# A change to a kernel

A Trainium2 kernel in Tile. Each change is traced through the code before it is run; then its result is given, and at the end why.

## The reference

~~~python
import jax, jax.numpy as jnp
from jax import lax
import numpy as np
D_MODEL = 1024
BATCH = 1
SEQ = 1024
DEPTH = 1
N_META = 16
HEAD_DIM = 64
ATTN_HEADS = (D_MODEL // 2) // HEAD_DIM
KV_HEADS = 2
GQA_GROUP = ATTN_HEADS // KV_HEADS
ATTN_WIDTH = ATTN_HEADS * HEAD_DIM
KV_WIDTH = KV_HEADS * HEAD_DIM
LRU_WIDTH = D_MODEL // 2
LRU_BLOCKS = 8
LRU_BLOCK = LRU_WIDTH // LRU_BLOCKS
LRU_C = 8.0
CONV_WIDTH = 4
WINDOW = 128
BLOCK = 128
PAD = BLOCK - N_META
MIX_WIDTH = ATTN_WIDTH + LRU_WIDTH
IN_WIDTH = ATTN_WIDTH + 2 * KV_WIDTH + 2 * LRU_WIDTH
D_FF = 4 * D_MODEL
EPS = 1e-6
NEG = -1e30
kernel_name = "hymba_griffin_swa_sink_hybrid"
def rmsnorm(x, g):
    xf = x.astype(jnp.float32)
    y = xf * lax.rsqrt(jnp.mean(xf * xf, axis=-1, keepdims=True) + EPS)
    return (y * g.astype(jnp.float32)).astype(x.dtype)
def causal_depthwise_conv(x, w, b):
    c = x.shape[-1]
    y = lax.conv_general_dilated(
        x, w[:, None, :].astype(x.dtype), window_strides=(1,),
        padding=[(CONV_WIDTH - 1, 0)],
        dimension_numbers=("NWC", "WIO", "NWC"), feature_group_count=c)
    return y + b.astype(x.dtype)
def rg_lru(x, w_a, b_a, w_x, b_x, lam):
    bsz, t, _ = x.shape
    xb = x.reshape(bsz, t, LRU_BLOCKS, LRU_BLOCK)
    gate_r = jnp.einsum("btnc,ncd->btnd", xb, w_a).reshape(bsz, t, LRU_WIDTH) + b_a
    gate_i = jnp.einsum("btnc,ncd->btnd", xb, w_x).reshape(bsz, t, LRU_WIDTH) + b_x
    r = jax.nn.sigmoid(gate_r.astype(jnp.float32))
    i = jax.nn.sigmoid(gate_i.astype(jnp.float32))
    log_a = -LRU_C * r * jax.nn.softplus(-lam.astype(jnp.float32))
    a = jnp.exp(log_a)
    mult = jnp.sqrt(-jnp.expm1(2.0 * log_a))
    u = mult * (i * x.astype(jnp.float32))
    def combine(left, right):
        a_l, b_l = left
        a_r, b_r = right
        return a_l * a_r, a_r * b_l + b_r
    _, h = lax.associative_scan(combine, (a, u), axis=1)
    return h
def sliding_window_attention_with_sinks(q, k, v, sinks):
    bsz, t, _, _ = q.shape
    pad_cfg = ((0, 0), (PAD, 0), (0, 0), (0, 0))
    qp, kp, vp = jnp.pad(q, pad_cfg), jnp.pad(k, pad_cfg), jnp.pad(v, pad_cfg)
    tp = t + PAD
    nb = tp // BLOCK
    qb = qp.reshape(bsz, nb, BLOCK, KV_HEADS, GQA_GROUP, HEAD_DIM)
    kb = kp.reshape(bsz, nb, BLOCK, KV_HEADS, HEAD_DIM)
    vb = vp.reshape(bsz, nb, BLOCK, KV_HEADS, HEAD_DIM)
    blk_pad = ((0, 0), (1, 0), (0, 0), (0, 0), (0, 0))
    kk = jnp.concatenate([jnp.pad(kb, blk_pad)[:, :-1], kb], axis=2)
    vv = jnp.concatenate([jnp.pad(vb, blk_pad)[:, :-1], vb], axis=2)
    scale = HEAD_DIM ** -0.5
    s = jnp.einsum("bnqkgd,bnskd->bnkgqs", qb, kk,
                   preferred_element_type=jnp.float32) * scale
    blk = jnp.arange(nb)[:, None] * BLOCK
    qpos = blk + jnp.arange(BLOCK)[None, :]
    kpos = blk - BLOCK + jnp.arange(2 * BLOCK)[None, :]
    diff = qpos[:, :, None] - kpos[:, None, :]
    valid = (diff >= 0) & (diff < WINDOW) & (kpos[:, None, :] >= PAD)
    s = jnp.where(valid[None, :, None, None], s, NEG)
    sink = sinks.astype(jnp.float32).reshape(1, 1, KV_HEADS, GQA_GROUP, 1, 1)
    m = jnp.maximum(jnp.max(s, axis=-1, keepdims=True), sink)
    p = jnp.exp(s - m)
    denom = jnp.sum(p, axis=-1, keepdims=True) + jnp.exp(sink - m)
    o = jnp.einsum("bnkgqs,bnskd->bnqkgd", (p / denom).astype(v.dtype), vv)
    return o.reshape(bsz, tp, ATTN_WIDTH)[:, PAD:]
def setup_inputs(seed: int = 0) -> dict:
    key = jax.random.key(seed)
    ks = jax.random.split(key, 20)
    f32 = jnp.float32
    def nrm(k, shape, scale):
        return jax.random.normal(k, shape, f32) * scale
    u = jax.random.uniform(ks[10], (DEPTH, LRU_WIDTH), f32, 0.9, 0.999)
    a0 = u ** (1.0 / LRU_C)
    lru_lambda = jnp.log(a0) - jnp.log1p(-a0)
    return {
        "x": nrm(ks[0], (BATCH, SEQ, D_MODEL), 1.0),
        "meta_tokens": nrm(ks[1], (N_META, D_MODEL), 1.0),
        "g_pre_mix": 1.0 + nrm(ks[2], (DEPTH, D_MODEL), 0.05),
        "w_in": nrm(ks[3], (DEPTH, D_MODEL, IN_WIDTH), D_MODEL ** -0.5),
        "conv_w": nrm(ks[4], (DEPTH, CONV_WIDTH, LRU_WIDTH), CONV_WIDTH ** -0.5),
        "conv_b": nrm(ks[5], (DEPTH, LRU_WIDTH), 0.01),
        "w_a": nrm(ks[6], (DEPTH, LRU_BLOCKS, LRU_BLOCK, LRU_BLOCK), LRU_BLOCK ** -0.5),
        "b_a": nrm(ks[7], (DEPTH, LRU_WIDTH), 0.01),
        "w_x": nrm(ks[8], (DEPTH, LRU_BLOCKS, LRU_BLOCK, LRU_BLOCK), LRU_BLOCK ** -0.5),
        "b_x": nrm(ks[9], (DEPTH, LRU_WIDTH), 0.01),
        "lru_lambda": lru_lambda,
        "attn_sinks": nrm(ks[11], (DEPTH, ATTN_HEADS), 0.5),
        "w_out": nrm(ks[12], (DEPTH, MIX_WIDTH, D_MODEL), MIX_WIDTH ** -0.5),
        "g_post_mix": 1.0 + nrm(ks[13], (DEPTH, D_MODEL), 0.05),
        "g_pre_ffn": 1.0 + nrm(ks[14], (DEPTH, D_MODEL), 0.05),
        "w_ff1": nrm(ks[15], (DEPTH, D_MODEL, D_FF), D_MODEL ** -0.5),
        "w_ff2": nrm(ks[16], (DEPTH, D_FF, D_MODEL), D_FF ** -0.5),
        "g_post_ffn": 1.0 + nrm(ks[17], (DEPTH, D_MODEL), 0.05),
    }
def reference(x, meta_tokens, g_pre_mix, w_in, conv_w, conv_b, w_a, b_a, w_x, b_x,
              lru_lambda, attn_sinks, w_out, g_post_mix, g_pre_ffn, w_ff1, w_ff2,
              g_post_ffn):
    bsz = x.shape[0]
    meta = jnp.broadcast_to(meta_tokens[None].astype(x.dtype), (bsz, N_META, D_MODEL))
    h = jnp.concatenate([meta, x], axis=1)
    t = h.shape[1]
    split_at = [ATTN_WIDTH, ATTN_WIDTH + KV_WIDTH, ATTN_WIDTH + 2 * KV_WIDTH,
                ATTN_WIDTH + 2 * KV_WIDTH + LRU_WIDTH]
    for l in range(DEPTH):
        u = rmsnorm(h, g_pre_mix[l])
        z = u @ w_in[l]
        q, k, v, xr, yr = jnp.split(z, split_at, axis=-1)
        attn = sliding_window_attention_with_sinks(
            q.reshape(bsz, t, ATTN_HEADS, HEAD_DIM),
            k.reshape(bsz, t, KV_HEADS, HEAD_DIM),
            v.reshape(bsz, t, KV_HEADS, HEAD_DIM),
            attn_sinks[l])
        xr = causal_depthwise_conv(xr, conv_w[l], conv_b[l])
        hr = rg_lru(xr, w_a[l], b_a[l], w_x[l], b_x[l], lru_lambda[l])
        rec = (jax.nn.gelu(yr.astype(jnp.float32)) * hr).astype(h.dtype)
        mix = jnp.concatenate([attn.astype(h.dtype), rec], axis=-1) @ w_out[l]
        h = h + rmsnorm(mix, g_post_mix[l])
        u = rmsnorm(h, g_pre_ffn[l])
        f = jnp.square(jax.nn.relu(u @ w_ff1[l])) @ w_ff2[l]
        h = h + rmsnorm(f, g_post_ffn[l])
    return h[:, N_META:]
_drawn_inputs = setup_inputs
def setup_inputs(seed=0):
    import zlib
    import numpy as np
    out = dict(_drawn_inputs(seed))
    spreads = {}
    factors = {'b_a': 33.567, 'b_x': 25.66, 'attn_sinks': 8.0}
    for name, (base, spread) in spreads.items():
        noise = np.random.default_rng([zlib.crc32(name.encode()), seed]).standard_normal(out[name].shape)
        drawn = base * np.exp(spread * noise) if base else spread * noise
        out[name] = __import__('jax').numpy.asarray(drawn.astype(out[name].dtype))
    for name, factor in factors.items():
        out[name] = (out[name] * factor).astype(out[name].dtype)
    return out
~~~

## The kernel

This version passes the check below.

~~~python
import math
from contextlib import ExitStack, contextmanager
import concourse.bass as bass
import concourse.tile as tile
from concourse import mybir
from concourse.masks import make_identity
from concourse._compat import with_exitstack
F32 = mybir.dt.float32
F32R = mybir.dt.float32r
AF = mybir.ActivationFunctionType
ALU = mybir.AluOpType
PSUM = bass.MemoryType.PSUM
DRAM = bass.MemoryType.DRAM
P = 128
D = 1024
KC = D // P
T = 1024
NMETA = 16
TT = T + NMETA
HD = 64
NPAIR = 4
NLRU = 4
DFF = 4096
NFF = DFF // P
EPS = 1e-6
NEG = -1e30
FILL_LAG = 1000
Q_COL, K_COL, V_COL, X_COL, Y_COL = 0, 512, 640, 768, 1280
@with_exitstack
def hybrid_layer(
    ctx: ExitStack,
    tc: tile.TileContext,
    x, meta_tokens, g_pre_mix, w_in, conv_w, conv_b, w_a, b_a, w_x, b_x,
    lru_lambda, attn_sinks, w_out, g_post_mix, g_pre_ffn, w_ff1, w_ff2,
    g_post_ffn, out,
):
    nc = tc.nc
    x, out = x[0], out[0]
    w_in, w_out, w_ff1, w_ff2 = w_in[0], w_out[0], w_ff1[0], w_ff2[0]
    const = ctx.enter_context(tc.tile_pool(name="const", bufs=1))
    small = ctx.enter_context(tc.tile_pool(name="small", bufs=4))
    slab = ctx.enter_context(tc.tile_pool(name="slab", bufs=1))
    ps = ctx.enter_context(tc.tile_pool(name="ps", bufs=2, space=PSUM))
    dpool = ctx.enter_context(tc.tile_pool(name="dpool", bufs=1, space=DRAM))
    bufs = {"raw": 2, "ws": 4, "a": 16, "b": 17, "c": 8, "d": 4, "e": 2}
    uid = [0]
    def slot(tag, shape, dt=F32):
        uid[0] += 1
        return slab.tile(shape, dt, tag=tag, name=f"{tag}{uid[0]}", bufs=bufs[tag])
    def pair(tag, shape):
        return slot(tag, shape, F32R), slot(tag, shape, F32R)
    def bank(tag, shape=(P, 512)):
        uid[0] += 1
        return ps.tile(list(shape), F32, tag=tag, name=f"ps_{tag}{uid[0]}")
    def f32(ap):
        return ap.bitcast(F32)
    @contextmanager
    def deferred(n):
        tc.cur_priority += n
        yield
        tc.cur_priority -= n
    last_lut = [None]
    def lut(*args, **kwargs):
        ins = nc.scalar.activation(*args, **kwargs).ins
        if last_lut[0] is not None:
            tc.add_manual_dep(
                ins, last_lut[0],
                mybir.DependencyInfo(
                    mybir.DependencyClass.NoSync, mybir.DependencyReason.DATA
                ),
                reason="lut",
            )
        last_lut[0] = ins.name
    def split(hi, lo, src, eng=None):
        if eng is None:
            nc.scalar.copy(hi, src)
        else:
            eng.tensor_copy(hi, src)
        low = nc.vector.tensor_tensor(lo, src, f32(hi), op=ALU.subtract).ins
        mark[0] = low.name
        return low
    mark = [None]
    def behind(name, *inss):
        for ins in inss:
            tc.add_manual_dep(
                ins, name,
                mybir.DependencyInfo(
                    mybir.DependencyClass.NoSync, mybir.DependencyReason.DATA
                ),
                reason="order",
            )
    def split_scaled(hi, lo, src, scale):
        nc.scalar.activation(hi, src, AF.Copy, scale=scale)
        nc.vector.scalar_tensor_tensor(
            lo, src, scale, f32(hi), op0=ALU.mult, op1=ALU.subtract
        )
    def mm3(dst, lhs, rhs, start, stop):
        (lh, ll), (rh, rl) = lhs, rhs
        nc.tensor.matmul(dst, lh, rh, start=start, stop=False, skip_group_check=True)
        nc.tensor.matmul(dst, lh, rl, start=False, stop=False, skip_group_check=True)
        nc.tensor.matmul(dst, ll, rh, start=False, stop=stop, skip_group_check=True)
    ident = const.tile([P, P], F32, name="ident")
    make_identity(nc, ident)
    meta_t = slot("d", [NMETA, D])
    nc.sync.dma_start(meta_t, meta_tokens)
    xt = []
    def load_x(i):
        t_ = slot("c", [P, D])
        nc.sync.dma_start(t_, x[i * P : (i + 1) * P, :])
        xt.append(t_)
    load_x(0)
    load_x(1)
    g_r = slot("e", [16, P])
    nc.sync.dma_start(g_r[0:8, :], g_pre_mix.rearrange("o (k p) -> (o k) p", p=P))
    nc.sync.dma_start(g_r[8:16, :], g_pre_ffn.rearrange("o (k p) -> (o k) p", p=P))
    gcol = const.tile([P, 16], F32, name="gcol")
    pg = bank("o")
    nc.tensor.transpose(pg[:, :16], g_r, ident[:16, :16])
    nc.vector.tensor_copy(gcol, pg[:, :16])
    g_mix_col, g_ffn_col = gcol[:, 0:8], gcol[:, 8:16]
    half_pow = const.tile([P, 1], F32, name="half_pow")
    nc.gpsimd.memset(half_pow, -0.5)
    def rstd_of(ssq_parts, n=P):
        ms = small.tile([P, 1], F32, name="ms", tag="ms")
        if len(ssq_parts) == 1:
            nc.gpsimd.tensor_scalar(ms[:n], ssq_parts[0], EPS, None, op0=ALU.add)
        else:
            nc.vector.scalar_tensor_tensor(
                ms[:n], ssq_parts[0], EPS, ssq_parts[1], op0=ALU.add, op1=ALU.add
            )
        rs = small.tile([P, 1], F32, name="rs", tag="rs")
        nc.gpsimd.tensor_tensor(rs[:n], ms[:n], half_pow[:n], op=ALU.pow)
        return rs[:n]
    def load_cols(cols, tag="ws"):
        raw = slot("raw", [P, KC, P])
        o = 0
        for c0, n in cols:
            w, lo = c0
            nc.sync.dma_start(
                raw[:, :, o : o + n],
                w[:, lo : lo + n].rearrange("(k p) c -> p k c", p=P),
            )
            o += n
        hi, lo_ = pair(tag, [P, KC, P])
        split(hi, lo_, raw)
        return hi, lo_
    def w_q(j):
        return load_cols(
            [((w_in, Q_COL + HD * j), HD), ((w_in, Q_COL + HD * (j + 4)), HD)]
        )
    def w_x_chunk(c):
        return load_cols([((w_in, X_COL + P * c), P)])
    def w_y_chunk(c):
        return load_cols([((w_in, Y_COL + P * c), P)])
    u = [pair("a", [P, TT]) for _ in range(KC)]
    RMS_SC = 1.0 / math.sqrt(D)
    def norm_rows(src, n):
        xn = slot("d", [P, D])
        ssq = small.tile([P, 1], F32, name="ssq", tag="ssq")
        nc.scalar.activation(xn[:n], src, AF.Square, scale=RMS_SC, accum_out=ssq[:n])
        rs = rstd_of([ssq[:n]], n)
        nc.vector.tensor_scalar(xn[:n], src, rs, None, op0=ALU.mult)
        return xn
    def project(w, pieces, sink):
        wh, wl = w
        for t0, n in pieces:
            acc = bank("acc")
            for kc in range(KC):
                uh, ul = u[kc]
                mm3(
                    acc[:, :n], (wh[:, kc, :], wl[:, kc, :]),
                    (uh[:, t0 : t0 + n], ul[:, t0 : t0 + n]),
                    kc == 0, kc == KC - 1,
                )
            sink(acc[:, :n], t0, n)
    ALL = [(0, 272), (272, 256), (528, 256), (784, 256)]
    REAL2 = [(16, 512), (528, 512)]
    zero = slot("ws", [P, 512])
    nc.vector.memset(zero, 0.0)
    km = const.tile([P, 4, P], F32R, name="km")
    vm = const.tile([P, 2, P], F32R, name="vm")
    nc.vector.tensor_copy(km.rearrange("p a b -> p (a b)"), zero)
    nc.vector.tensor_copy(vm.rearrange("p a b -> p (a b)"), zero[:, :256])
    flip = [0]
    def normed(b):
        rows = [(meta_t, NMETA)] if b == 0 else []
        rows += [(xt[2 * b], P), (xt[2 * b + 1], P)]
        return [(norm_rows(s[:m], m), m) for s, m in rows]
    def transposed(b, xn):
        t0, n = ALL[b]
        for kc in range(KC):
            flip[0] += 1
            pt = bank(("pt", "o", "s")[flip[0] % 3])
            o = 0
            for s, m in xn:
                nc.tensor.transpose(
                    pt[:, o : o + m], s[:m, kc * P : (kc + 1) * P], ident[:m, :m]
                )
                o += m
            uh, ul = u[kc]
            split_scaled(
                uh[:, t0 : t0 + n], ul[:, t0 : t0 + n], pt[:, :n],
                g_mix_col[:, kc : kc + 1],
            )
    def fetch(cols, tag="raw"):
        raw = slot(tag, [P, KC, P])
        o = 0
        for lo, n in cols:
            nc.sync.dma_start(
                raw[:, :, o : o + n],
                w_in[:, lo : lo + n].rearrange("(k p) c -> p k c", p=P),
            )
            o += n
        return raw
    def split_w(raw, tag="ws"):
        hi, lo_ = pair(tag, [P, KC, P])
        split(hi, lo_, raw)
        return hi, lo_
    xn = normed(0)
    rk = fetch([(K_COL, P)])
    rv = fetch([(V_COL, P)])
    rq = fetch([(Q_COL, HD), (Q_COL + 4 * HD, HD)], "e")
    load_x(2)
    load_x(3)
    rx = fetch([(X_COL, P)], "e")
    for i in range(4, 8):
        load_x(i)
    wk = split_w(rk, "b")
    wv = split_w(rv, "b")
    transposed(0, xn)
    wq = split_w(rq)
    wx = split_w(rx)
    nsink = const.tile([P, 8], F32, name="nsink")
    nc.sync.dma_start(nsink, attn_sinks[0].partition_broadcast(P))
    prm_r = slot("d", [8, 512])
    nc.sync.dma_start(prm_r[0:4, :], conv_w[0])
    for i, src in enumerate((conv_b, b_a, b_x, lru_lambda)):
        nc.sync.dma_start(prm_r[4 + i : 5 + i, :], src)
    khh = [slot("b", [P, T], F32R) for _ in range(2)]
    kl = [slot("b", [P, T], F32R) for _ in range(2)]
    vk = [slot("b", [P, 8, P], F32R) for _ in range(2)]
    HALF = (slice(0, HD), slice(HD, P))
    vt = slot("c", [P, TT])
    for h in range(2):
        nc.gpsimd.memset(f32(kl[h][HALF[1 - h]]), 0.0)
    def put_k(hh, lo, src):
        for h in range(2):
            r, o = HALF[h], HALF[1 - h]
            nc.scalar.copy(hh[h][r], src[r])
            nc.vector.tensor_copy(hh[h][o], src[r])
            nc.vector.tensor_tensor(lo[h][r], src[r], f32(hh[h][r]), op=ALU.subtract)
    def sink_k(acc, t0, n):
        o = 0
        if t0 == 0:
            m = slice(0, NMETA)
            put_k(
                [km[:, 0, m], km[:, 1, m]], [km[:, 2, m], km[:, 3, m]], acc[:, m]
            )
            o = NMETA
        c = slice(t0 + o - NMETA, t0 - NMETA + n)
        put_k(
            [khh[0][:, c], khh[1][:, c]], [kl[0][:, c], kl[1][:, c]], acc[:, o:]
        )
    def sink_v(acc, t0, n):
        nc.scalar.copy(vt[:, t0 : t0 + n], acc)
    def new_q():
        q = pair("b", [P, T])
        def sink_q(acc, t0, n):
            c = slice(t0 - NMETA, t0 - NMETA + n)
            for h in range(2):
                r, o = HALF[h], HALF[1 - h]
                split_scaled(q[h][r, c], q[h][o, c], acc[r], HD ** -0.5)
        return q, sink_q
    def new_x(tag="d"):
        xr = slot(tag, [P, TT])
        def sink_x(acc, t0, n):
            nc.scalar.copy(xr[:, t0 : t0 + n], acc)
        return xr, sink_x
    q0, sink_q0 = new_q()
    xr0, sink_x0 = new_x("c")
    for b in range(4):
        if b:
            transposed(b, normed(b))
        piece = [ALL[b]]
        project(wk, piece, sink_k)
        project(wv, piece, sink_v)
        project(wq, piece if b else [(16, 256)], sink_q0)
        project(wx, piece, sink_x0)
    prm = const.tile([P, NLRU, 8], F32, name="prm")
    pp = bank("o")
    for c in range(NLRU):
        nc.tensor.transpose(
            pp[:, c * 8 : (c + 1) * 8], prm_r[:, c * P : (c + 1) * P], ident[:8, :8]
        )
    nc.vector.tensor_copy(prm.rearrange("p a b -> p (a b)"), pp[:, :32])
    nc.vector.tensor_scalar(nsink, nsink, -1.0, None, op0=ALU.mult)
    mask = const.tile([P, 256], F32, name="mask")
    nc.gpsimd.memset(mask, 0.0)
    nc.gpsimd.affine_select(
        out=mask[:, 0:P], in_=mask[:, 0:P], pattern=[[1, P]], compare_op=ALU.is_gt,
        fill=NEG, base=0, channel_multiplier=-1,
    )
    nc.gpsimd.affine_select(
        out=mask[:, P:256], in_=mask[:, P:256], pattern=[[-1, P]],
        compare_op=ALU.is_ge, fill=NEG, base=0, channel_multiplier=1,
    )
    mask1 = const.tile([P, 256], F32, name="mask1")
    nc.gpsimd.memset(mask1[:, 0:P], NEG)
    nc.gpsimd.memset(mask1[:, 0:NMETA], 0.0)
    nc.gpsimd.affine_select(
        out=mask1[:, 0:NMETA], in_=mask1[:, 0:NMETA], pattern=[[1, NMETA]],
        compare_op=ALU.is_gt, fill=NEG, base=P - NMETA, channel_multiplier=-1,
    )
    nc.gpsimd.tensor_copy(mask1[:, P:256], mask[:, P:256])
    lam = prm[:, :, 7]
    sm = [const.tile([P, NLRU], F32, name=f"sm{i}") for i in range(5)]
    base_e = const.tile([P, NLRU], F32, name="base_e")
    nc.vector.memset(base_e, math.e)
    nabs, ee, sv, s2, acc4 = sm
    nc.vector.scalar_tensor_tensor(nabs, lam, -1.0, lam, op0=ALU.mult, op1=ALU.min)
    nc.gpsimd.tensor_tensor(ee, base_e, nabs, op=ALU.pow)
    nc.vector.tensor_scalar(sv, ee, 2.0, None, op0=ALU.add)
    nc.vector.reciprocal(sv, sv)
    nc.vector.tensor_tensor(sv, sv, ee, op=ALU.mult)
    nc.vector.tensor_tensor(s2, sv, sv, op=ALU.mult)
    nc.vector.tensor_scalar(acc4, s2, 1.0 / 15, 1.0 / 13, op0=ALU.mult, op1=ALU.add)
    for k in (11, 9, 7, 5, 3, 1):
        nc.vector.tensor_tensor(acc4, acc4, s2, op=ALU.mult)
        nc.vector.tensor_scalar(acc4, acc4, 1.0 / k, None, op0=ALU.add)
    nc.vector.tensor_tensor(acc4, acc4, sv, op=ALU.mult)
    nc.vector.tensor_scalar(sv, lam, -1.0, 0.0, op0=ALU.mult, op1=ALU.max)
    nc.vector.scalar_tensor_tensor(sv, acc4, 2.0, sv, op0=ALU.mult, op1=ALU.add)
    m8sp = const.tile([P, NLRU], F32, name="m8sp")
    m4sp = const.tile([P, NLRU], F32, name="m4sp")
    nc.vector.tensor_scalar(m8sp, sv, -8.0, None, op0=ALU.mult)
    nc.vector.tensor_scalar(m4sp, sv, -4.0, None, op0=ALU.mult)
    def put_v(dst, src):
        for h in range(2):
            hi, lo = dst[h][..., HALF[h]], dst[h][..., HALF[1 - h]]
            split(hi, lo, src[..., HALF[h]])
    pv = bank("o")
    nc.tensor.transpose(pv[:NMETA, :P], vt[:, :NMETA], ident)
    put_v([vm[:NMETA, 0, :], vm[:NMETA, 1, :]], pv[:NMETA, :P])
    for b in range(2):
        pv = bank("pt", (P, 4, P))
        for i in range(4):
            o = NMETA + (4 * b + i) * P
            nc.tensor.transpose(pv[:, i, :], vt[:, o : o + P], ident)
        put_v([vk[0][:, 4 * b : 4 * b + 4, :], vk[1][:, 4 * b : 4 * b + 4, :]], pv)
    at = [[None] * 4 for _ in range(2)]
    def at_pair(cp):
        for half in range(2):
            at[half][cp] = pair("b", [P, 2, 512])
    def scores(j, half, q):
        sn = [slot("c", [P, 4, 257]) for _ in range(2)]
        negm = small.tile([P, 2, 4], F32, name="negm", tag="negm")
        den = small.tile([P, 2, 4], F32, name="den", tag="den")
        rden = small.tile([P, 2, 4], F32, name="rden", tag="rden")
        for h in range(2):
            nc.vector.tensor_copy(
                sn[h][:, :, 256], nsink[:, j + 4 * h : j + 4 * h + 1].to_broadcast([P, 4])
            )
        for bp in range(2):
            for h in range(2):
                sp_ = bank("s", (P, 2, 256))
                def qk(dst, b, hi, lo):
                    c = slice(b * P, (b + 1) * P)
                    nc.tensor.matmul(
                        dst, q[h][:, c], hi, start=True, stop=False,
                        skip_group_check=True,
                    )
                    nc.tensor.matmul(
                        dst, q[h][:, c], lo, start=False, stop=True,
                        skip_group_check=True,
                    )
                for i in range(2):
                    b = 4 * half + 2 * bp + i
                    if b == 0:
                        qk(sp_[:, i, 0:P], b, km[:, h, :], km[:, 2 + h, :])
                        qk(sp_[:, i, P:256], b, khh[h][:, 0:P], kl[h][:, 0:P])
                    else:
                        c = slice((b - 1) * P, (b + 1) * P)
                        qk(sp_[:, i, :], b, khh[h][:, c], kl[h][:, c])
                for i in range(2):
                    b = 4 * half + 2 * bp + i
                    k = 2 * bp + i
                    nc.vector.tensor_tensor_reduce(
                        out=sn[h][:, k, 0:256], in0=sp_[:, i, :],
                        in1=mask1 if b == 0 else mask, scale=-1.0,
                        scalar=nsink[:, j + 4 * h : j + 4 * h + 1],
                        op0=ALU.add, op1=ALU.min, accum_out=negm[:, h, k : k + 1],
                    )
                    lut(
                        sn[h][:, k, :], sn[h][:, k, :], AF.Exp, scale=-1.0,
                        bias=negm[:, h, k : k + 1], accum_out=den[:, h, k : k + 1],
                    )
        for h in range(2):
            nc.vector.reciprocal(rden[:, h, :], den[:, h, :])
            for k in range(4):
                nc.vector.tensor_scalar(
                    sn[h][:, k, 0:256], sn[h][:, k, 0:256], rden[:, h, k : k + 1],
                    None, op0=ALU.mult,
                )
        return sn
    def attend(j, half, sn):
        flat = [t_.rearrange("p a b -> p (a b)") for t_ in sn]
        for h in range(2):
            ph, pl = pair("c", [P, 1024])
            for bp in range(2):
                pt = bank("pt")
                for i in range(2):
                    for s in range(2):
                        o = (2 * i + s) * P
                        nc.tensor.transpose(
                            pt[:, o : o + P],
                            sn[h][:, 2 * bp + i, s * P : (s + 1) * P], ident,
                        )
                c = slice(512 * bp, 512 * bp + 512)
                split(ph[:, c], pl[:, c], pt)
            po = bank("o")
            def av(kb, oc, n, pc, first, last):
                v = vm[:, h, :] if kb == 0 else vk[h][:, kb - 1, :]
                for k, p_ in enumerate((ph, pl)):
                    nc.tensor.matmul(
                        po[:, oc : oc + n], v, p_[:, pc : pc + n],
                        start=first and k == 0, stop=last and k == 1,
                        skip_group_check=True,
                    )
            kb0 = 4 * half
            av(kb0, 0, P, 0, True, False)
            for i in range(3):
                av(kb0 + 1 + i, i * P, 256, P + 256 * i, False, False)
            av(kb0 + 4, 3 * P, P, 7 * P, False, True)
            r, o = HALF[h], HALF[1 - h]
            part, whole = flat[h][r, 0:512], flat[0][r, 512:1024]
            nc.scalar.copy(part, po[o, :])
            nc.vector.tensor_tensor(whole, po[r, :], part, op=ALU.add)
        ah, al = at[half][j // 2]
        split(ah[:, j % 2, :], al[:, j % 2, :], flat[0][:, 512:1024])
    xc = [None] * NLRU
    def conv(c, xr, tag="d"):
        y = slot(tag, [P, TT])
        nc.vector.tensor_scalar(
            y, xr, prm[:, c, 3:4], prm[:, c, 4:5], op0=ALU.mult, op1=ALU.add
        )
        for k in (2, 1, 0):
            s = 3 - k
            nc.vector.scalar_tensor_tensor(
                y[:, s:], xr[:, : TT - s], prm[:, c, k : k + 1], y[:, s:],
                op0=ALU.mult, op1=ALU.add,
            )
        xc[c] = y
    ys = [None] * NLRU
    def fill_q(j):
        def run(w):
            q, sink = new_q()
            project(w, REAL2, sink)
            qs[j] = q
        return run
    def fill_x(c):
        def run(w):
            xr, sink = new_x()
            project(w, ALL, sink)
            conv(c, xr, "b" if c == 3 else "d")
        return run
    def fill_y(c):
        def run(w):
            y = slot("b" if c == 1 else "d", [P, T])
            def sink(acc, t0, n):
                nc.vector.tensor_copy(y[:, t0 - NMETA : t0 - NMETA + n], acc)
            project(w, REAL2, sink)
            ys[c] = y
        return run
    qs = [q0] + [None] * 3
    conv(0, xr0)
    fills = []
    for kind, j in (("q", 1), ("x", 1), ("q", 2), ("x", 2), ("x", 3), ("q", 3)):
        if kind == "q":
            fills.append((lambda j=j: w_q(j), fill_q(j)))
        else:
            fills.append((lambda j=j: w_x_chunk(j), fill_x(j)))
    for c in range(NLRU):
        fills.append((lambda c=c: w_y_chunk(c), fill_y(c)))
    loaded = [fills[0][0]()]
    def next_fill():
        i = len(loaded) - 1
        if i + 1 < len(fills):
            loaded.append(fills[i + 1][0]())
        else:
            loaded.append(None)
        fills[i][1](loaded[i])
    prev = None
    for j in range(NPAIR):
        for half in range(2):
            if j % 2 == 0 and half == 0:
                at_pair(j // 2)
            sn = scores(j, half, qs[j])
            if True:
                with deferred(FILL_LAG):
                    next_fill()
            if prev is not None:
                attend(*prev)
            prev = (j, half, sn)
    attend(*prev)
    graw = slot("e", [P, 2, NLRU, P])
    nc.gpsimd.memset(graw, 0.0)
    for i, w in enumerate((w_a, w_x)):
        for s in range(2):
            r = slice(HD * s, HD * s + HD)
            nc.sync.dma_start(
                graw[r, i, :, r], w[0, s::2].rearrange("n c d -> c n d")
            )
    gh = slot("e", [P, 2, NLRU, P], F32R)
    gl = slot("b", [P, 2, NLRU, P], F32R)
    split(gh, gl, graw)
    rg = [None] * NLRU
    def gates(c):
        ch, cl = pair("b", [P, TT])
        split(ch, cl, xc[c])
        rg[c] = []
        for i in range(2):
            t_ = slot("c", [P, TT])
            for t0, n in ((0, 348), (348, 348), (696, 344)):
                flip[0] += 1
                acc = bank(("s", "pt", "o")[flip[0] % 3])
                mm3(
                    acc[:, :n], (gh[:, i, c, :], gl[:, i, c, :]),
                    (ch[:, t0 : t0 + n], cl[:, t0 : t0 + n]), True, True,
                )
                lut(
                    t_[:, t0 : t0 + n], acc[:, :n], AF.Sigmoid,
                    bias=prm[:, c, 5 + i : 6 + i],
                )
            rg[c].append(t_)
        nc.vector.tensor_tensor(t_, t_, xc[c], op=ALU.mult)
    av = [None] * NLRU
    def decay(c):
        r = rg[c][0]
        av[c] = slot("b", [P, TT])
        lut(av[c], r, AF.Exp, scale=m8sp[:, c : c + 1])
        lut(r, r, AF.Tanh, scale=m4sp[:, c : c + 1])
    def recur(c):
        r, gi = rg[c]
        lut(r, r, AF.Sqrt, scale=-1.0)
        nc.vector.scalar_tensor_tensor(r, av[c], 1.0, r, op0=ALU.add, op1=ALU.mult)
        nc.vector.tensor_tensor(gi, gi, r, op=ALU.mult)
        nc.vector.tensor_tensor_scan(r, av[c], gi, 0.0, op0=ALU.mult, op1=ALU.add)
    def rec_out(c, half):
        o = 512 * half
        y, h = ys[c][:, o : o + 512], rg[c][0]
        lut(y, y, AF.Gelu_apprx_tanh)
        nc.vector.tensor_tensor(y, y, h[:, NMETA + o : NMETA + o + 512], op=ALU.mult)
        ah, al = at[half][2 + c // 2]
        split(ah[:, c % 2, :], al[:, c % 2, :], y)
    wo_raw = [None] * KC
    def load_wo(kc, tag):
        raw = slot(tag, [P, D])
        if kc < 4:
            nc.sync.dma_start(raw[0:HD, :], w_out[HD * kc : HD * kc + HD, :])
            o = HD * (kc + 4)
            nc.sync.dma_start(raw[HD:P, :], w_out[o : o + HD, :])
        else:
            nc.sync.dma_start(raw, w_out[P * kc : P * kc + P, :])
        wo_raw[kc] = raw
    wo = [None] * KC
    def split_wo(kc, tag, eng=None):
        wo[kc] = pair(tag, [P, D])
        split(wo[kc][0], wo[kc][1], wo_raw[kc], eng)
    for c in range(NLRU):
        gates(c)
    for _ in range(2):
        next_fill()
    for cs in ((0, 1), (2, 3)):
        for c in cs:
            decay(c)
        for c in cs:
            recur(c)
    load_wo(0, "raw")
    load_wo(1, "raw")
    load_wo(2, "d")
    load_wo(3, "raw")
    split_wo(0, "ws", nc.vector)
    for kc in range(1, 4):
        split_wo(kc, "a")
    for cp in (2, 3):
        at[0][cp] = pair("b", [P, 2, 512])
    for c in range(NLRU):
        rec_out(c, 0)
    for kc in range(4, KC):
        load_wo(kc, ("d", "raw")[kc % 2])
        split_wo(kc, "a")
    for cp in (2, 3):
        at[1][cp] = pair("b", [P, 2, 512])
    for c in range(NLRU):
        rec_out(c, 1)
    gmix_b = slot("e", [P, D])
    nc.scalar.dma_start(gmix_b, g_post_mix[0].partition_broadcast(P))
    t4_dram = dpool.tile([P, 2, 4, 512], F32, name="t4_dram")
    u2f = [[None] * 4 for _ in range(2)]
    def out_mm(t, po, kcs):
        half, o = t // 4, (t % 4) * P
        s = slice(o, o + P)
        for n in range(2):
            c = slice(512 * n, 512 * n + 512)
            for kc in kcs:
                ah, al = at[half][kc // 2]
                mm3(
                    po[n], (ah[:, kc % 2, s], al[:, kc % 2, s]),
                    (wo[kc][0][:, c], wo[kc][1][:, c]), kc == 0, kc == KC - 1,
                )
    def out_banks(t):
        tag = ("pt", "o", "acc", "s", "pt", "acc", "s", "pt")[t]
        return [bank(tag), bank(tag)]
    def out_norm(t, po):
        xr = slot("d", [P, D])
        nc.sync.dma_start(xr, x[t * P : (t + 1) * P, :])
        h = slot("raw", [P, D])
        ssq = [small.tile([P, 1], F32, name=f"sq{n}", tag=f"sq{n}") for n in range(2)]
        for n in range(2):
            c = slice(512 * n, 512 * n + 512)
            nc.scalar.activation(
                h[:, c], po[n], AF.Square, scale=RMS_SC, accum_out=ssq[n]
            )
        rs = rstd_of(ssq)
        for n in range(2):
            c = slice(512 * n, 512 * n + 512)
            nc.vector.scalar_tensor_tensor(
                h[:, c], po[n], rs, gmix_b[:, c], op0=ALU.mult, op1=ALU.mult
            )
        nc.vector.tensor_tensor(h, h, xr, op=ALU.add)
        nc.sync.dma_start(out[t * P : (t + 1) * P, :], h)
        ssq2 = small.tile([P, 1], F32, name="ssq", tag="ssq")
        nc.scalar.activation(xr, h, AF.Square, scale=RMS_SC, accum_out=ssq2)
        rs2 = rstd_of([ssq2])
        nc.vector.tensor_scalar(xr, h, rs2, None, op0=ALU.mult)
        return xr
    def u2_tiles(t, xn):
        half = t // 4
        if u2f[half][0] is None:
            u2f[half] = [slot("c", [P, 2, 512]) for _ in range(4)]
        o = (t % 4) * P
        for k4 in range(0, KC, 4):
            pt = bank("o", (P, 4, P))
            for i in range(4):
                kc = k4 + i
                nc.tensor.transpose(pt[:, i, :], xn[:, kc * P : (kc + 1) * P], ident)
            for i in range(0, 4, 2):
                kc = k4 + i
                dst = u2f[half][kc // 2]
                if k4:
                    nc.vector.tensor_tensor(
                        dst[:, :, o : o + P], pt[:, i : i + 2, :],
                        g_ffn_col[:, kc : kc + 2].to_broadcast([P, 2, P]), op=ALU.mult,
                    )
                    continue
                for n in range(2):
                    nc.scalar.activation(
                        dst[:, n, o : o + P], pt[:, i + n, :], AF.Copy,
                        scale=g_ffn_col[:, kc + n : kc + n + 1],
                    )
    w1v = w_ff1.rearrange("(b k p) c -> b p k c", b=2, p=P)
    def w1_load(dst, b, p, a0, a1):
        c0 = 256 * p
        nc.sync.dma_start(dst, w1v[b][:, :, c0 + P * a0 : c0 + P * a1])
    def combine(dst, x0, x1, op):
        return nc.vector.tensor_tensor(dst, x0, x1, op=op).ins
    def operand(tiles):
        pairs = []
        for t_ in tiles:
            hi, lo = pair("b", [P, 2, 512])
            split(hi, lo, t_)
            pairs.append((hi, lo))
        return pairs
    def product(acc, w, op, first):
        wh, wl = w
        for kc in range(4):
            hh, ll = op[kc // 2]
            mm3(
                acc, (wh[:, kc, :], wl[:, kc, :]), (hh[:, kc % 2, :], ll[:, kc % 2, :]),
                first and kc == 0, kc == 3,
            )
    LO, HI = slice(0, P), slice(P, 2 * P)
    s_dram = dpool.tile([16, P, 4, 256], F32, name="s_dram")
    def prep_a(p, late=None):
        r0 = slot("raw", [P, 4, 256])
        w1_load(r0, 0, p, 0, 2)
        r1 = slot("a" if 2 <= p < 6 else "d", [P, 4, 256])
        w1_load(r1, 1, p, 0, 2)
        a11, a21, a12, a22 = r0[:, :, LO], r0[:, :, HI], r1[:, :, LO], r1[:, :, HI]
        sums = [
            combine(a22, a21, a22, ALU.add), combine(a21, a11, a21, ALU.subtract)
        ]
        if late:
            behind(late, *sums)
        hi, lo = pair("ws", [P, 4, 256])
        if p in a11_early:
            split(hi[:, :, HI], lo[:, :, HI], a21)
            first = a11_early[p]
        else:
            split(hi, lo, r0)
            first = hi[:, :, LO], lo[:, :, LO]
        combine(a11, a22, a11, ALU.subtract)
        hl = slot("e", [P, 2, 4, P], F32R)
        split(hl[:, 0], hl[:, 1], a11)
        combine(a12, a12, a11, ALU.subtract)
        nc.gpsimd.dma_start(s_dram[p], r1)
        return first, (hl[:, 0], hl[:, 1]), (hi[:, :, HI], lo[:, :, HI])
    def early(b, p0, hl):
        raw = slot("raw", [P, 2, 4, P])
        for k in range(2):
            w1_load(raw[:, k], b, p0 + k, 0, 1)
        split(*hl, raw)
        return {p0 + k: (hl[0][:, k], hl[1][:, k]) for k in range(2)}
    a11_early, a12_early = {}, {}
    def fetch_b(p):
        r1 = slot(("e", "raw")[p % 2], [P, 4, 256])
        nc.sync.dma_start(r1, s_dram[p])
        return r1
    def prep_b(p):
        hi, lo = pair("ws", [P, 4, 256])
        split(hi, lo, raw_b.pop(p))
        return (hi[:, :, HI], lo[:, :, HI]), (hi[:, :, LO], lo[:, :, LO])
    def fetch_c(p):
        r1 = slot(("e", "raw")[third.index(p) % 2], [P, 4, 256])
        w1_load(r1, 1, p, 0, 2)
        return r1
    def prep_c(p):
        r1 = raw_c.pop(p)
        hi, lo = pair("ws", [P, 4, 256])
        split(hi, lo, r1)
        return (hi[:, :, LO], lo[:, :, LO]), (hi[:, :, HI], lo[:, :, HI])
    fb = {k: [None] * 8 for k in ("11", "12", "21", "22")}
    FTAG = {
        "11": ["d", "b", "d", "b", "c", "b", "b", "b"],
        "12": ["a"] * 8, "21": ["a"] * 8, "22": ["c"] * 7 + ["d"],
    }
    def block(k, p):
        q = p // 2
        if fb[k][q] is None:
            fb[k][q] = slot(FTAG[k][q], [P, 2, 512])
        return fb[k][q][:, p % 2, :]
    def activate(k, q):
        t_ = fb[k][q]
        nc.scalar.activation(t_, t_, AF.Relu)
        nc.scalar.activation(t_, t_, AF.Square)
    pos = [out_banks(t) for t in range(4)]
    for t in range(4):
        out_mm(t, pos[t], range(4))
    xns = {}
    wa, ya = {}, {}
    ESH = [P, 2, 4, P]
    def p1(p, w):
        ya[p] = bank(("acc", "s")[p // 2 % 2])
        product(ya[p], w, b11, True)
        nc.scalar.copy(block("11", p), ya[p])
    def p2(p, w):
        y2 = bank("pt")
        product(y2, w, b21, True)
        nc.vector.tensor_tensor(block("11", p), y2, block("11", p), op=ALU.add)
    for t in range(8):
        po = pos[t] if t < 4 else out_banks(t)
        out_mm(t, po, range(4 if t < 4 else 0, KC))
        for t_ in {4: (0,), 5: (2,), 6: (4,), 7: (5,)}.get(t, ()):
            u2_tiles(t_, xns[t_])
        xns[t] = out_norm(t, po)
        for t_ in {4: (1,), 5: (3,), 7: (6,)}.get(t, ()):
            u2_tiles(t_, xns[t_])
        if t == 4:
            a11_early.update(early(0, 0, pair("a", ESH)))
        if t == 5:
            b11 = operand(u2f[0][0:2])
            a12_early.update(early(1, 0, pair("ws", ESH)))
        if t == 6:
            b21 = operand(u2f[0][2:4])
            hl = slot("b", ESH, F32R), slot("e", ESH, F32R)
            a11_early.update(early(0, 2, hl))
    for p in range(2):
        p1(p, a11_early[p])
    for p in range(2):
        p2(p, a12_early[p])
    t3 = [slot("a", [P, 2, 512]) for _ in range(2)]
    t2 = [slot("a", [P, 2, 512]) for _ in range(2)]
    ot2 = [pair("b", [P, 2, 512]) for _ in range(2)]
    def t_sums(c):
        for i in range(2):
            combine(t3[i][:, :, c], u2f[1][2 + i][:, :, c], u2f[1][i][:, :, c], ALU.subtract)
            combine(t2[i][:, :, c], t3[i][:, :, c], u2f[0][i][:, :, c], ALU.add)
            hi, lo = ot2[i]
            split(hi[:, :, c], lo[:, :, c], t2[i][:, :, c])
    t_sums(slice(0, 3 * P))
    wa[0] = prep_a(0)
    u2_tiles(7, xns[7])
    t_sums(slice(3 * P, 4 * P))
    urgent = mark[0]
    for p in range(2, 4):
        p1(p, a11_early[p])
    a12_early.update(early(1, 2, pair("a", ESH)))
    for p in range(2, 4):
        p2(p, a12_early[p])
    ot3 = [pair("b", [P, 2, 512]) for _ in range(2)]
    for i in range(2):
        behind(urgent, split(*ot3[i], t3[i]))
    wa[1] = prep_a(1, urgent)
    def t_rest(k):
        i = k % 2
        if k < 2:
            behind(mark[0], combine(u2f[1][i], u2f[1][i], u2f[0][i], ALU.subtract))
        elif k < 4:
            behind(mark[0], combine(t2[i], u2f[0][2 + i], t2[i], ALU.subtract))
        else:
            hl = pair("a", [P, 2, 512])
            late = mark[0]
            behind(late, split(*hl, t2[i]))
            for n in range(2):
                nc.sync.dma_start(t4_dram[:, n, 2 * i : 2 * i + 2, :], f32(hl[n]))
    raw_b, raw_c = {}, {}
    for p in range(16):
        if p + 2 < 16:
            wa[p + 2] = prep_a(p + 2, None if p else urgent)
        if p >= 13:
            raw_b[p - 13] = fetch_b(p - 13)
        product(ya[p], wa[p][1], ot2, False)
        nc.scalar.copy(block("12", p), ya[p])
        if 4 <= p + 2 < 16:
            p1(p + 2, wa[p + 2][0])
        product(ya[p], wa[p][2], ot3, False)
        nc.scalar.copy(block("21", p), ya[p])
        if 3 <= p < 9:
            t_rest(p - 3)
        if p == 14:
            ot1 = operand(u2f[1][0:2])
    third = [4, 5, 0, 6, 1, 7, 2, 8, 3] + list(range(9, 16))
    wb = {0: prep_b(0)}
    ob22 = operand(u2f[1][2:4])
    yb = {}
    def p5(p):
        yb[p] = bank(("pt", "o")[p % 2])
        product(yb[p], wb[p][0], ot1, True)
        nc.vector.tensor_tensor(block("22", p), yb[p], block("21", p), op=ALU.add)
    p5(0)
    for p in range(16):
        if p + 3 < 16:
            raw_b[p + 3] = fetch_b(p + 3)
        elif p > 13:
            raw_c[third[p - 14]] = fetch_c(third[p - 14])
        if p + 1 < 16:
            wb[p + 1] = prep_b(p + 1)
            p5(p + 1)
        if p == 15:
            wc = {third[0]: prep_c(third[0])}
        product(yb[p], wb[p][1], ob22, False)
        nc.vector.tensor_tensor(block("12", p), yb[p], block("12", p), op=ALU.add)
        if p % 2:
            activate("22", p // 2)
            activate("12", p // 2)
        if p == 2:
            ob21 = operand(u2f[0][2:4])
    ot4 = [pair("b", [P, 2, 512]) for _ in range(2)]
    for n in range(2):
        for i in range(2):
            nc.sync.dma_start(f32(ot4[i][n]), t4_dram[:, n, 2 * i : 2 * i + 2, :])
    def product_by_parts(acc, w, op):
        for k, (a, b) in enumerate(((0, 0), (1, 0), (0, 1))):
            for kc in range(4):
                nc.tensor.matmul(
                    acc, w[a][:, kc, :], op[kc // 2][b][:, kc % 2, :],
                    start=k == 0 and kc == 0, stop=k == 2 and kc == 3,
                    skip_group_check=True,
                )
    w2v = w_ff2.rearrange("(q s a p) (b c) -> q a b p s c", s=2, a=2, p=P, b=2)
    ADD, SUB = ALU.add, ALU.subtract
    PLAN = [
        (("12", "22", ADD), ((0, 0),), (("1", 0, 1.0), ("1", 1, -1.0))),
        (("12", "11", SUB), ((0, 0), (0, 1), ADD), (("1", 1, 1.0),)),
        (("11", "22", ADD), ((0, 0), (1, 1), ADD), (("0", 0, 1.0), ("1", 1, 1.0))),
        (("11",), ((0, 1), (1, 1), SUB), (("0", 1, 1.0), ("1", 1, 1.0))),
        (("22",), ((1, 0), (0, 0), SUB), (("0", 0, 1.0), ("1", 0, 1.0))),
        (("11", "21", ADD), ((1, 1),), (("0", 0, -1.0), ("0", 1, 1.0))),
        (("21", "22", SUB), ((1, 0), (1, 1), ADD), (("0", 0, 1.0),)),
    ]
    def fetch_2(n):
        i, q = steps[n]
        wx = PLAN[i][1]
        tags = (("raw", "e"), ("e", "raw"))[n % 2]
        raws = []
        for (a, b), tag in zip(wx[:2], tags):
            if len(wx) == 3 and wx[2] is ADD and raws and (
                q % 3 < 2 if i < 6 else q in (0, 2, 4)
            ):
                nc.gpsimd.dma_start(raws[0], w2v[q, a, b], accum_op=ADD)
                break
            r = slot(tag, [P, 2, 512])
            nc.sync.dma_start(r, w2v[q, a, b])
            raws.append(r)
        return raws
    def prep_2(n, tag="ws"):
        i, q = steps[n]
        fx, wx, _ = PLAN[i]
        raws = raw_2.pop(n)
        if len(raws) == 2:
            ins = combine(raws[0], raws[0], raws[1], wx[2])
            if i == 6:
                behind(w_low[0], ins)
        wh, wl = pair(tag, [P, 2, 512])
        w_low[0] = split(wh, wl, raws[0]).name
        if len(fx) == 3:
            f = slot("b", [P, 2, 512])
            combine(f, fb[fx[0]][q], fb[fx[1]][q], fx[2])
        else:
            f = fb[fx[0]][q]
        fh, fl = pair("b", [P, 2, 512])
        split(fh, fl, f)
        return fh, fl, wh, wl
    facc = {}
    steps = [(i, q) for i in range(7) for q in range(8)]
    ready, raw_2 = {}, {}
    w_low = [None]
    done = set()
    for n, p in enumerate(third):
        if n + 2 < 16:
            raw_c[third[n + 2]] = fetch_c(third[n + 2])
        if n >= 13:
            raw_2[n - 13] = fetch_2(n - 13)
        if n + 1 < 16:
            wc[third[n + 1]] = prep_c(third[n + 1])
        if n == 15:
            ready[0] = prep_2(0)
        if p not in a12_early:
            y2 = bank(("acc", "s")[p % 2])
            product(y2, wc[p][0], ob21, True)
            nc.vector.tensor_tensor(block("11", p), y2, block("11", p), op=ALU.add)
        y4 = bank(("pt", "o")[p % 2])
        if n == 0:
            product_by_parts(y4, wc[p][1], ot4)
        else:
            product(y4, wc[p][1], ot4, True)
        nc.vector.tensor_tensor(block("21", p), y4, block("21", p), op=ALU.add)
        done.add(p)
        if p ^ 1 in done:
            activate("11", p // 2)
            activate("21", p // 2)
    COLS = (slice(0, 512), slice(512, 1024))
    def squares(sq, src, n):
        p_ = small.tile([P, 1], F32, name=f"sq{n}", tag=f"sq{n}")
        nc.scalar.activation(sq, src, AF.Square, scale=RMS_SC, accum_out=p_)
        return p_
    def finish_early(j):
        acc = facc["1", j]
        o = slot("a", [P, D])
        ssq = [squares(o[:, c], acc[:, c], n) for n, c in enumerate(COLS)]
        nc.vector.scalar_tensor_tensor(
            o, acc, rstd_of(ssq), gffn_b, op0=ALU.mult, op1=ALU.mult
        )
        t = 4 + j
        nc.gpsimd.dma_start(out[t * P : (t + 1) * P, :], o, accum_op=ALU.add)
    halves = {}
    def finish_half(j):
        o = slot("a", [P, D])
        acc, c = facc["0", j], COLS[1]
        ssq = small.tile([P, 1], F32, name=f"late{j}", tag=f"late{j}", bufs=1)
        nc.scalar.activation(
            o[:, c], acc[:, c], AF.Square, scale=RMS_SC, accum_out=ssq
        )
        h = None
        if j > 1:
            h = slot("d", [P, D])
            nc.sync.dma_start(h, out[j * P : (j + 1) * P, :])
            nc.gpsimd.tensor_scalar(ssq, ssq, EPS, None, op0=ALU.add)
            behind(w_low[0], combine(o[:, c], acc[:, c], gffn_b[:, c], ALU.mult))
        halves[j] = h, o, ssq
    def finish_late(j, y, parts):
        h, o, ssq = halves[j]
        acc = facc["0", j]
        for k, c in enumerate(parts):
            yield k
            ins = combine(acc[:, c], y[k], acc[:, c], ALU.add)
            if k == 1:
                behind(w_low[0], ins)
            if j < 2:
                w_low[0] = nc.vector.scalar_tensor_tensor(
                    o, acc, rstd_of([squares(o[:, c], acc[:, c], 0), ssq]), gffn_b,
                    op0=ALU.mult, op1=ALU.mult,
                ).ins.name
                nc.gpsimd.dma_start(out[j * P : (j + 1) * P, :], o, accum_op=ALU.add)
                continue
            part = small.tile([P, 1], F32, name=f"part{k}", tag=f"part{k}")
            nc.vector.tensor_tensor_reduce(
                out=o[:, c], in0=acc[:, c], in1=acc[:, c], scale=RMS_SC * RMS_SC,
                scalar=ssq, op0=ALU.mult, op1=ALU.add, accum_out=part,
            )
            ssq = part
        if j < 2:
            return
        rs = small.tile([P, 1], F32, name="rs", tag="rs")
        nc.gpsimd.tensor_tensor(rs, ssq, half_pow, op=ALU.pow)
        c = COLS[0]
        combine(o[:, c], acc[:, c], gffn_b[:, c], ALU.mult)
        for c, eng in zip(COLS[::-1], (nc.sync, nc.scalar)):
            w_low[0] = nc.vector.scalar_tensor_tensor(
                o[:, c], o[:, c], rs, h[:, c], op0=ALU.mult, op1=ALU.add
            ).ins.name
            eng.dma_start(out[j * P : (j + 1) * P, c], o[:, c])
    written = set()
    def evict(i, j, y, late):
        for half, b, sign in PLAN[i][2]:
            if (half, j) not in facc:
                facc[half, j] = slot("b" if half == "1" else "a", [P, D])
            dst = facc[half, j][:, COLS[b]]
            if (half, j, b) not in written:
                written.add((half, j, b))
                nc.scalar.activation(dst, y, AF.Copy, scale=sign)
            elif sign > 0:
                behind(late, combine(dst, y, dst, ALU.add))
            else:
                behind(late, combine(dst, dst, y, ALU.subtract))
    def step_mm(acc, j, q, ops, cols):
        fh, fl, wh, wl = ops
        c = slice(j * P, (j + 1) * P)
        for s_ in range(2):
            mm3(
                acc, (fh[:, s_, c], fl[:, s_, c]),
                (wh[:, s_, cols], wl[:, s_, cols]),
                q == 0 and s_ == 0, q == 7 and s_ == 1,
            )
    HALVES = (slice(0, 256), slice(256, 512))
    def col_parts(i, j):
        return HALVES if i == 6 and j == 3 else COLS[:1]
    LAST = 3
    EARLY = [(5, 3), (5, 5), (5, 7), (6, 1)]
    old = None
    for n, (i, q) in enumerate(steps):
        if n + 3 < len(steps):
            raw_2[n + 3] = fetch_2(n + 3)
        if n + 1 < len(steps):
            late = w_low[0]
            ready[n + 1] = prep_2(n + 1, "a" if n + 1 >= len(steps) - LAST else "ws")
        if q == 0:
            old = None if i == 0 else accs
            accs = [[bank(("acc", "s", "pt", "o")[j])] for j in range(4)]
            if i == 6:
                evict(5, 0, old[0][0], late)
                accs[3] = [accs[3][0][:, :256], bank("acc")[:, :256]]
        if n < len(steps) - LAST:
            for j in range(4):
                for acc, cols in zip(accs[j], col_parts(i, j)):
                    step_mm(acc, j, q, ready[n], cols)
            del ready[n]
        if old and (q > 0 or i < 6) and q < 4:
            evict(i - 1, q, old[q][0], late)
        if i == 5 and q == 0:
            gffn_b = slot("a", [P, D])
            nc.scalar.dma_start(gffn_b, g_post_ffn[0].partition_broadcast(P))
        if (i, q) in EARLY:
            finish_early(EARLY.index((i, q)))
        if i == 6 and 1 <= q < 5:
            finish_half(q - 1)
    for j in range(4):
        parts = col_parts(6, j)
        for k in finish_late(j, accs[j], parts):
            for n in sorted(ready):
                step_mm(accs[j][k], j, steps[n][1], ready[n], parts[k])
_INS = ['x', 'meta_tokens', 'g_pre_mix', 'w_in', 'conv_w', 'conv_b', 'w_a', 'b_a', 'w_x',
        'b_x', 'lru_lambda', 'attn_sinks', 'w_out', 'g_post_mix', 'g_pre_ffn', 'w_ff1',
        'w_ff2', 'g_post_ffn']
_OUTS = [((1, 1024, 1024), 'float32')]
def kernel(**inputs):
    import numpy as _np
    import concourse.bacc as _bacc
    import concourse.tile as _tile
    from concourse import mybir as _mybir
    from concourse.bass_utils import run_bass_kernel_spmd as _run
    nc = _bacc.Bacc(
        "TRN2", target_bir_lowering=False, num_devices=1, dynamic_dma_scratch_size=1024
    )
    arrays, args = {}, []
    for name in _INS:
        a = _np.ascontiguousarray(inputs[name])
        arrays[f"in_{name}_dram"] = a
        args.append(nc.dram_tensor(f"in_{name}_dram", a.shape, _mybir.dt.from_np(a.dtype), kind="ExternalInput").ap())
    for i, (shape, dtype) in enumerate(_OUTS):
        dt = _mybir.dt.from_np(_np.dtype(dtype))
        args.append(nc.dram_tensor(f"out_{i}_dram", shape, dt, kind="ExternalOutput").ap())
    with _tile.TileContext(nc, schedule_with_timeline_sim=True) as tc:
        hybrid_layer(tc, *args)
    r = _run(nc, [arrays], core_ids=[0])
    got = tuple(r.results[0][f"out_{i}_dram"] for i in range(len(_OUTS)))
    return got[0]
~~~

## The check

Each version is built for the chip and then run in the instruction-level simulator with its race detector on. The run must end, and the outputs must be finite and agree with the reference within bounds. A version can fail by a data race, a semaphore race, a deadlock, NaN or inf, wrong values, a read of memory that it has not written, or a refusal by the build. The simulator fills memory that was never written with NaN and refuses most reads of bytes that still belong to an earlier tile. Tile gives a tile its slot at its first write; tiles of one tag take their slots in the order in which the code first writes them, while other ready work may be reordered; a deadlock over slots is found when the kernel is built.

## Change 1, to the kernel above

~~~diff
--- before.py
+++ after.py
@@ -878,14 +878,18 @@
         (("11", "21", ADD), ((1, 1),), (("0", 0, -1.0), ("0", 1, 1.0))),
         (("21", "22", SUB), ((1, 0), (1, 1), ADD), (("0", 0, 1.0),)),
     ]
+    LASTW = [
+        ("raw", None), ("e", "raw"), ("b", None), ("b", None), ("raw", "e"), ("b", None),
+        ("e", "raw"), ("b", None),
+    ]
     def fetch_2(n):
         i, q = steps[n]
         wx = PLAN[i][1]
-        tags = (("raw", "e"), ("e", "raw"))[n % 2]
+        tags = (("raw", "e"), ("e", "raw"))[n % 2] if i < 6 else LASTW[q]
         raws = []
         for (a, b), tag in zip(wx[:2], tags):
             if len(wx) == 3 and wx[2] is ADD and raws and (
-                q % 3 < 2 if i < 6 else q in (0, 2, 4)
+                q % 3 < 2 if i < 6 else tag is None
             ):
                 nc.gpsimd.dma_start(raws[0], w2v[q, a, b], accum_op=ADD)
                 break
@@ -1028,9 +1032,11 @@
     LAST = 3
     EARLY = [(5, 3), (5, 5), (5, 7), (6, 1)]
     old = None
+    fetched = 3
     for n, (i, q) in enumerate(steps):
-        if n + 3 < len(steps):
-            raw_2[n + 3] = fetch_2(n + 3)
+        while fetched < min(n + (4 if n < 45 else 6), len(steps)):
+            raw_2[fetched] = fetch_2(fetched)
+            fetched += 1
         if n + 1 < len(steps):
             late = w_low[0]
             ready[n + 1] = prep_2(n + 1, "a" if n + 1 >= len(steps) - LAST else "ws")
~~~

### Trace

1. The hunks, in order.
 - Hunk 1 adds `LASTW`, eight tag pairs for the steps with i = 6. In `fetch_2` those steps take `tags` from `LASTW[q]`, and the accumulate test for i = 6 becomes `tag is None`. Touched: tags "raw" (2 slots), "e" (2 slots), and, new for this use, "b" (17 slots).
 - Hunk 2 replaces the single `fetch_2(n + 3)` by a `while` with a counter `fetched` that starts at 3 and runs to `min(n + (4 if n < 45 else 6), len(steps))`. Touched: the keys of `raw_2` and the order of the fetches.

2. Is each key of `raw_2` written once and before its pop? Keys 0, 1, 2 come from the `third` loop (`if n >= 13: raw_2[n - 13] = fetch_2(n - 13)`).
 - At n=0 the limit is 4, so key 3 is fetched, as before. At n=44 the limit is 48, so key 47 is fetched.
 - At n=45 the limit is 51, so 48, 49, 50 are fetched. Then n=46 gives 51, n=47 gives 52, n=48 gives 53, n=49 gives 54, n=50 gives 55, and later trips fetch none.
 - `prep_2(n + 1)` pops key n+1 in trip n: key 48 at n=47, key 55 at n=54. Every key is present, none is fetched twice, and `steps` has 56 entries.

3. Which loads does each i = 6 step make? `PLAN[6][1]` is `((1, 0), (1, 1), ADD)`, so the zip gives two trips. In the first, `raws` is empty, so a slot is always made with the first tag, which is never None. In the second, None selects `nc.gpsimd.dma_start(raws[0], ..., accum_op=ADD)` and `break`; otherwise a second slot is made.
 - q = 0, 2, 3, 5, 7 accumulate and return one tile. q = 1, 4, 6 return two, and `prep_2` adds them through `len(raws) == 2`. Each step computes the sum W10 + W11 exactly once. `slot(None, ...)` is never reached. For i < 6 the tags are never None and the old `q % 3 < 2` test remains.

4. Is the "b" tile legal for this use? The new tile is `[P, 2, 512]` F32, 4096 bytes per partition. Tag "b" already holds `[P, TT]`, 4160 bytes, so no slot grows and the pool total is unchanged. The accumulating DMA is issued from GpSimd; the Trainium skill (DMA: Bandwidth & Descriptors) ties accumulation to that path, and source and destination are both F32. No cast arises.

5. Can the accumulate meet the first load unordered? That skill page warns that an accumulate reads its destination and writes later, so it needs the earlier DMA's semaphore. Here both DMAs name the same tile `raws[0]`: the sync load writes it and the accumulate follows in code. Tile tracks that dependency and emits the wait; the copy and subtract in `split` then depend on the accumulate. The changed code has no `tile_critical` and bypasses no tracking.

6. "raw" has 2 slots; does the longer prefetch lock it? Steps of i = 5 carry one weight tile: an even n takes raw, an odd n takes e. When trip 45 begins, 46 holds raw and 47 holds e; 44 and 45 have been split.
 - First writes of raw from here: 48, second of 49, first of 52, second of 54. 48 takes the second slot. 49's second load needs raw46 back, which `prep_2(46)` releases later in the same trip. Does that wait close a circle? `split` of 46 needs raw46's load, already first-written, plus "ws" slots freed by the matmuls of step 44. Neither needs a fetch of 48 to 50. A later-coded release is allowed, since other ready work may move ahead.
 - 52's raw needs 48 back, released by `prep_2(48)`. 54's raw needs 49 back, released by `prep_2(49)`. Each release depends only on lower-numbered fetches.

7. "e": 47, first of 49, second of 52, first of 54. 49 takes the second slot. 52 waits for `prep_2(47)` and 54 for `prep_2(49)`. Within one step the two tags also cannot cross: step 49 needs raw46 and a free e, step 52 needs raw48 and e47, step 54 needs raw49 and e49. All point backwards in step number.

8. "b": is there room, given that a raw tile for step 50 is first written before the f, fh, fl of step 46? Held when trip 45 begins:
 - `facc["1", j]` for j = 1, 2, 3, as `finish_early(0)` ran at (5, 3), n=43: 3.
 - `fb["11"]` with tag "b" is q = 1, 3, 5, 6, 7. For i=5, q = 1, 3, 5 were last read in preps 41, 43, 45, so 6 and 7 remain: 2.
 - fh, fl of step 45: 2; those of step 44 may still be draining: 2; f of 45 perhaps: 1.
 - Total 10 at most. raw50 makes 11, and f, fh, fl of 46 make 14, under 17.

9. A later "b" trip: at n=48, raw50, 51, 53 are held (3), `facc["1", 3]` (1), fh and fl of 48 (2) and perhaps 47 (2), f, fh, fl of 49 (3), an old f (1): 12. At the end, preps 53, 54, 55 keep fh and fl because `LAST = 3` delays their matmuls: 6, plus raw55, one f and step 52's pair: 10. No allocation has to wait for a matmul written after it.

10. Do the manual orders make a cycle? `combine` for q = 1, 4, 6 gets `behind(w_low[0], ins)`, where `w_low[0]` is the low part of the preceding split (48, 51, 53) or an earlier Vector instruction. It points backwards in code. Those lows need fetches 48, 51, 53, none of which needs a slot released by the waiting combine: 51 and 53 use "b", and 48 precedes it in raw. No circle.

11. Queues: SP carries the waiting load for 49's raw, and Pool carries the accumulates of 48, 50, 51, 53, 55 plus the `pow` of `rstd_of` and the accumulates into `out`. The accumulate of 50 waits for its own first load, which needs a free "b" slot (step 8). `finish_early` uses "a" slots, untouched. The loads of `h` at (6, 3) and (6, 4) use "d", untouched.

12. Values: DMA add and Vector add are both F32, and q=4 swaps one for the other, as q = 3, 5, 7 do in reverse. The operand fed to `split` is the same sum.

13. Weighing: the riskiest new access is the "b" raw tile of step 50, allocated ahead of the prep of 46 and then accumulated into. The count of 14 against `"b": 17` closes the slot side, and the shared tile `raws[0]` closes the ordering side. The raw load of 49 before the release of 46 is a wait but not a cycle. The forecast is a pass, with residual risk in slot deadlock.

Verdict before the run: it passes the check (chance of passing: 89 in 100).

### Result

The version passed the check. It also gave the right result on a Trainium2 chip.

## Why change 1 passed

A near version gave wrong values:

~~~text
output 0 (1, 1024, 1024): relative error 1.887e-01 (under 2e-2 is asked for); farthest at (0, 161, 101): -3.851656198501587 for -0.5497806072235107
~~~

From that version to this one:

~~~diff
--- before.py
+++ after.py
@@ -880,5 +880,6 @@
     ]
     LASTW = [
-        ("raw",), ("e", "raw"), ("b",), ("b",), ("raw", "e"), ("b",), ("e", "raw"), ("b",)
+        ("raw", None), ("e", "raw"), ("b", None), ("b", None), ("raw", "e"), ("b", None),
+        ("e", "raw"), ("b", None),
     ]
     def fetch_2(n):
@@ -889,5 +890,5 @@
         for (a, b), tag in zip(wx[:2], tags):
             if len(wx) == 3 and wx[2] is ADD and raws and (
-                q % 3 < 2 if i < 6 else len(tags) == 1
+                q % 3 < 2 if i < 6 else tag is None
             ):
                 nc.gpsimd.dma_start(raws[0], w2v[q, a, b], accum_op=ADD)
~~~

The change could most easily have broken in `for (a, b), tag in zip(wx[:2], tags):`. The accumulating DMA sits inside that loop, behind `and raws`, so it can be issued only on the second trip. `zip` stops at its shorter argument. In the passing version `("raw", None)` and `("b", None)` have two entries, so the second trip happens and `tag is None` selects `accum_op=ADD`.

The near version had `("raw",)` and `("b",)`. One trip ran, `raws` was still empty when the test was evaluated, and the loop ended. `len(tags) == 1` could therefore never lead to the accumulate. For q = 0, 2, 3, 5 and 7, `prep_2` got one tile, skipped `combine`, and split the block `(1, 0)` without `(1, 1)`.

`PLAN[6]` feeds only `("0", 0, 1.0)`, that is rows 0 to 511 and columns 0 to 511. The message's farthest point, `(0, 161, 101)`, lies there, and finite values with relative error 1.887e-01 fit a missing addend. The rule is Python's `zip`, read from the code; the message names no line.

The longer prefetch holds too: `"b": 17` covers the extra raw tiles.

The trace in hindsight. The forecast was right. Step 3 decided it: "the zip gives two trips", with None reached on the second trip after `raws` is filled. That is exactly the property the near version lacked.

Recounted: keys 48 to 50 fetched at n=45 and 55 at n=50; three orders of slot return in raw and two in e, all pointing backwards; 14, 12 and 10 tiles of "b" against 17; five accumulating steps.

Step 13 ranked the slots as riskiest, while the near run shows that the tag pairs were; step 3 had already closed them. The pass settles the slot-deadlock doubt for the build, and the chip run gave the right result.

To carry over. When a per-step table replaces a fixed pair inside a `zip` whose second trip issues an accumulating DMA, check that every entry is as long as the operand list; a short entry drops the addend silently.
